# A change to a kernel

A Trainium2 kernel in raw Bass. Each change is traced through the code before it is run; then its result is given, and at the end why.

## The inputs

From the reference program:

~~~python
D_MODEL = 1024
BATCH = 1
SEQ = 512
DEPTH = 2
GRID_W = 64
CTX_LEN = 256
N_MIXERS = 2
HEAD_DIM = 64
NORM_EPS = 1e-6
ATTN_SCALE = HEAD_DIM ** -0.5
A_HEADS = 16
A_KV_HEADS = 4
A_GROUP = A_HEADS // A_KV_HEADS
A_WIDTH = A_HEADS * HEAD_DIM
A_KV_WIDTH = A_KV_HEADS * HEAD_DIM
A_IN = 2 * A_WIDTH + 2 * A_KV_WIDTH
ROPE_THETA = 10000.0
ROPE_AXIS_DIM = HEAD_DIM // 2
ROPE_HALF = ROPE_AXIS_DIM // 2
Q_BLOCK = 128
B_HEADS = 16
B_WIDTH = B_HEADS * HEAD_DIM
B_IN = 4 * B_WIDTH
WIN_R = 8
WIN_C = 16
N_A_LAYERS = (DEPTH + N_MIXERS - 1) // N_MIXERS
N_B_LAYERS = DEPTH // N_MIXERS
DEPTH_2 = 1
M_HEADS = 4
M_HEAD_DIM = 256
M_WIDTH = M_HEADS * M_HEAD_DIM
M_CHUNK = 64
CONV_WIDTH = 4
N_HEADS = 8
N_KV_GROUPS = 2
N_HPG = N_HEADS // N_KV_GROUPS
N_HEAD_DIM = 64
N_WIDTH = N_HEADS * N_HEAD_DIM
N_KV_WIDTH = N_KV_GROUPS * N_HEAD_DIM
CMP_BLOCK = 32
CMP_STRIDE = 16
CMP_HIDDEN = 128
SEL_BLOCK = 64
SEL_TOPK = 16
WINDOW = 512
ROPE_THETA_2 = 500000.0
ROPE_DIM = N_HEAD_DIM // 4
def setup_inputs(seed=0):
    out = dict(first_inputs(seed))
    for name, value in second_inputs(seed + 1).items():
        if name != "x":
            out[name + "_2"] = value
    return out
def setup_inputs(seed=0):
    import zlib
    import numpy as np
    out = dict(_drawn_inputs(seed))
    spreads = {}
    factors = {'ctx': 2.834,
     'norm_g': 8.0,
     'b_mod': 8.0,
     'a_q_norm_g': 8.0,
     'a_k_norm_g': 8.0,
     'b_rpb': 8.0,
     'final_norm_g': 2.75,
     'norm_g_2': 3.229,
     'conv_q_b_2': 64.0,
     'conv_k_b_2': 64.0,
     'b_igate_2': 200.0,
     'mh_norm_g_2': 6.322,
     'cmp_pos_k_2': 8.0,
     'cmp_w1_k_2': 3.198,
     'cmp_w2_k_2': 3.309,
     'cmp_pos_v_2': 7.344,
     'b_nsa_gate_2': 8.0}
    for name, (base, spread) in spreads.items():
        noise = np.random.default_rng([zlib.crc32(name.encode()), seed]).standard_normal(out[name].shape)
        drawn = base * np.exp(spread * noise) if base else spread * noise
        out[name] = __import__('jax').numpy.asarray(drawn.astype(out[name].dtype))
    for name, factor in factors.items():
        out[name] = (out[name] * factor).astype(out[name].dtype)
    return out
~~~

## The kernel

This version passes the check below. Parts that the changes do not touch are left out, as marked.

~~~python
from contextlib import ExitStack
from dataclasses import dataclass
import numpy as np
import concourse.bass as bass
from concourse import mybir
ALU = mybir.AluOpType
ACT = mybir.ActivationFunctionType
AX = mybir.AxisListType
F32 = mybir.dt.float32
I32 = mybir.dt.int32
F32R = mybir.dt.float32r
P = 128
T = 512
LC = 256
NT = T + LC
D = 1024
KC = 8
# ... lines 18 to 24 left out
for _name, _w in (("c", 16), ("g0", 8), ("g1", 8), ("bm0", 24), ("bm1", 24), ("aqg", 1), ("akg", 1),
                  ("fg", 8), ("g2", 8), ("cqw", 32), ("cqb", 8), ("ckw", 32), ("ckb", 8), ("mhg", 8),
# ... lines 27 to 33 left out
for _name, _w in (("id", 128), ("ones", 128), ("tri", 128), ("p1", 128), ("p2", 128), ("blk", 128),
                  ("ind", 2), ("inv", 1), ("pick", 2), ("sel", 512), ("cm", 128), ("cmz", 128)):
    CCOLS[_name] = (_n, _w)
    _n += _w
# ... lines 38 to 46 stand in the diff
        u += [("bz", a - 2)] if a >= 2 else []
        u += [("bqk", 2 * a), ("bqk", 2 * a + 1), ("bv", a)]
    u += [("bz", 2), ("bz", 3)]
    u += [("bout", i) for i in range(4)]
    u += [("gw",)]
    for h in range(4):
        u += [("mq", h), ("mk", h), ("mv", h), ("mo", h), ("mz", h)]
# ... lines 54 to 69 left out
    def by(self, *key):
        c = self.count
        c.n += c.step
        assert self.value.setdefault(key, c.n) == c.n, key
        return c.sem, c.step
# ... lines 75 to 77 left out
    def then_inc(self, sem, step):
        return self
# ... lines 80 to 84 left out
class Waits:
    def __init__(self, eng):
        self.eng, self.passed = eng, {}
    def wait_ge(self, sem, value):
        if value > self.passed.get(id(sem), 0):
            self.passed[id(sem)] = value
            self.eng.wait_ge(sem, value)
# ... lines 92 to 105 left out
    def take(self, user, *release):
        g = self.groups[self.n % len(self.groups)]
        self.n += 1
        self.order.hold(user, g, *(release if isinstance(release[0], list) else [list(release)]))
        return g[0]
def build(nc, wu, vp, cc, cs1, xt, biasb, pos, out):
    ctx = ExitStack()
    with ctx:
# ... lines 114 to 119 left out
        def signal(name, step=1):
            return shared(name, 1, step)[0]
# ... lines 122 to 124 left out
        XX, XC = sb("XX", [P, KC * T]), sb("XC", [P, KC * LC])
        HX, HC = sb("HX", [P, KC * T], F32R), sb("HC", [P, KC * LC], F32R)
        LX, LCt = sb("LX", [P, KC * T], F32R), sb("LC", [P, KC * LC], F32R)
# ... lines 128 to 131 left out
        AR = sb("AR", [P, ASZ])
        class Rows:
            def __init__(self, x, y):
                self.x = x.rearrange("p (k n) -> p k n", k=KC)
                self.y = y.rearrange("p (k n) -> p k n", k=KC)
            def at(self, k, lo, hi):
                assert hi <= T or lo >= T
                return self.x[:, k, lo:hi] if lo < T else self.y[:, k, lo - T:hi - T]
        xT = Rows(XX[:, :], XC[:, :])
        H, L = Rows(HX[:, :], HC[:, :]), Rows(LX[:, :], LCt[:, :])
        class Arena:
            def __init__(self, at=0):
                self.at = at
            def __call__(self, n):
                self.at += n
                assert self.at <= ASZ, self.at
                return AR[:, self.at - n:self.at]
        def v(name, a=0, b=None):
            o, w = VCOLS[name]
            return V[:, o + a:o + (w if b is None else b)]
        def c(name, a=0, b=None):
            o, w = CCOLS[name]
            return C[:, o + a:o + (w if b is None else b)]
        small = [0]
        def smc(n):
            small[0] += n
            assert small[0] <= 640, small[0]
            return sm[:, small[0] - n:small[0]]
        def bank(b, n=512):
            return PS[:, 512 * b:512 * b + n]
# ... lines 162 to 168 left out
        s_proj = signal("projected")
        s_zero, s_silu, s_cs32, s_half = signal("cs32_zero"), signal("silu"), signal("cs32"), signal("half")
        s_modmm, s_mrow, s_modtr, s_mod = signal("mod_sums"), signal("mod_row"), signal("mod_turned"), signal("mod")
        s_sq, s_acc, s_sums, s_var, s_rs = signal("squares"), signal("squares_added"), signal("norm_sums"), signal("norm_var"), signal("norm_rs")
# ... lines 173 to 179 stand in the diff
        s_qsq, s_qraw, s_qsum, s_qvar, s_qrs = (signal("query_" + n) for n in ("squares", "raw", "sums", "var", "rs"))
        s_qrot, s_qsin, s_qcos, s_qrope = (signal("query_" + n) for n in ("rotated", "sin", "cos", "roped"))
        s_tanh, s_gate = signal("gate_tanh"), signal("gate")
        s_score, s_masked, s_max, s_neg, s_exp, s_inv, s_prob = (signal(n) for n in ("scores", "masked", "max", "neg_max", "exp", "inverse", "probs"))
        s_turn, s_turned_act, s_turned_dve, s_pv, s_post = (signal(n) for n in ("probs_turn", "turned_act", "turned_dve", "outputs", "outputs_kept"))
        s_bq, s_bk, s_bv, s_bvx = signal("b_query"), signal("b_key"), signal("b_value"), signal("b_value_cross")
# ... lines 186 to 191 left out
        s_vs, s_vm, s_vh = signal("v_sum"), signal("v_mean"), signal("v_centred")
# ... lines 193 to 205 left out
        plan, before, last = [], {}, {}
        def do(*item):
            plan.append(item)
# ... lines 209 to 216 left out
        def run(g):
            for _ in g:
                pass
# ... lines 220 to 244 left out
        def flush():
            quick[0] = True
            while pieces:
                tick()
            quick[0] = False
        class Unit:
            def __init__(self, *key):
                n = self.n = used[0]
                assert UNITS[n] == key, (UNITS[n], key)
                used[0] += 1
                self.plain = key[0] in PLAIN
                if not self.plain and n not in started:
                    split(n)
                while any(m <= n for m, _ in pieces):
                    tick()
            def done(self, ev, *key):
                unit_end[self.n] = (ev, key)
                if self.plain:
                    load(self.n + 2)
                split_ready()
        def unit_w(n, kk=8):
            return W[:, n % 2, :].rearrange("p (k f) -> p k f", k=kk)
        def pj(key, un, lo, hi, f0, phase, o, ks=range(8)):
# ... lines 268 to 273 left out
        def pjt(key, un, tile, phase, o):
            groups[key] = Group(key, un.n, True, 128 * tile, 128 * tile + 128, 0, 256, phase, o)
            if tile < 4:
                tick()
            for k in range(8):
                do("proj", key, k)
                yield 256 / 100
# ... lines 281 to 284 left out
        def mod_unit(l, u, pr, w, loaded_by, done):
            modps[l, u] = bank(pr.take(("mod", l, u), (s_mod, (l, u))))
# ... lines 287 to 296 left out
        def mod_units(l, us, pr):
            for u in us:
                un = Unit("mod", l, u)
                yield from mod_unit(l, u, pr, unit_w(un.n), (s_w[un.n % 2], (un.n,)), lambda: un.done(s_modmm, l, u))
        def early_unit(n, pr):
            w = early[n % 4].rearrange("p (k f) -> p k f", k=8)
            return mod_unit(0, EARLY[n], pr, w, (s_early[n % 4], (n,)), lambda: None)
        @dataclass
        class Norm:
            acc: object
            sq: list
            parts: tuple
# ... lines 309 to 313 left out
        norms = {}
        rcol, rcol2 = smc(6), smc(6)
        mhalf = smc(12)
        X_ONLY, X_CTX = ((0, 4),), ((0, 4), (4, 6))
        def norm(name, ar, parts, first, source, gain=None, r=None):
            n = 128 * parts[-1][1]
            norms[name] = Norm(ar(n), [ar(n) for _ in range(2)], parts, gain, rcol if r is None else r, first, source, {})
        def norm_sums(name, p, pr):
            norms[name].sums[p] = bank(pr.take(("nsum", name, p), (s_var, (name, p))))
            do("norm_sums", name, p)
        def close(name, p, pr):
            norm_sums(name, p, pr)
            do("norm_rs", name, p)
        dg = [AR[:, 13056 - 128 * (i + 1):13056 - 128 * i] for i in range(4)]
        dg_last, dg_prev, rbout = [None] * 4, {}, {}
        def rbroad(name, p, o):
            rbout[name] = o
            for i in range(*norms[name].parts[p]):
                dg_prev[name, i], dg_last[i % 4] = dg_last[i % 4], (name, i)
                do("rbroad", name, i)
        Rc = AR[:, 17152:17408]
        def part_of(name, i):
            return [lo <= i < hi for lo, hi in norms[name].parts].index(True)
        part_by = {}
        scaled = {}
        def modulate(l, Rb, rb, perm, hb, phase, first):
            a = smc(16).rearrange("p (f j) -> p f j", j=2)
            scaled[l] = (a, Rb, rb, perm, hb, phase, first)
            for k in range(KC):
# ... lines 343 to 346 left out
        def parts(phase, k, j, src, after, by):
            part_by[phase, k, j] = by
            partsrc[phase, k, j] = (src, after)
            do("parts", phase, k, j)
# ... lines 351 to 353 left out
        ONE = ring(*[(i,) for i in range(8)])
        MODS = ring((2,), (3,))
        K4 = [PS[:, 2048:3072], PS[:, 3072:4096]]
        cs = smc(16)
        cs32f = smc(256)
        cs32 = cs32f.rearrange("p (k j) -> p k j", j=32)
        mod = [smc(48).rearrange("p (f j) -> p f j", j=2) for _ in range(2)]
# ... lines 361 to 376 left out
        def keys_rows(j, ks):
            lo, hi = FULL[j]
            for m in range(2):
                run(pj(("ak", m, j), un, lo, hi, 128 * m, "a", K4[m][:, lo:hi], ks))
        for k in range(KC):
# ... lines 382 to 386 left out
        rbroad("a", 0, PS[:, 0:1024])
        for k in range(KC):
# ... lines 389 to 391 left out
        run(first[0])
        run(first[1])
        for m in range(2):
            for j in range(2):
                Order.hold(("ak", m, j), (4 + 2 * m + j,), [(s_kraw, (m,))])
        split(0)
        for n in range(0, 8, 2):
# ... lines 399 to 406 left out
            if n == 0:
                rbroad("a", 1, PS[:, 0:1024])
                do("scale_ctx", 0)
                un = Unit("ak")
# ... lines 411 to 414 left out
            if n < 6:
                run(first[n + 2])
                run(first[n + 3])
# ... lines 418 to 421 left out
        unv = Unit("av")
        un.done(s_proj, "ak", 1, 1)
# ... lines 424 to 429 left out
        PbA = [ar(NT) for _ in range(4)]
        PTbA = [ar(NT) for _ in range(2)]
        st = [smc(12).rearrange("p (i h) -> p i h", i=6) for _ in range(2)]
        C1, S1 = CS[:, 0:T], CS[:, T:2 * T]
        ksq, krr = [tmpS, PbA[0]], [PTbA[0], PTbA[1]]
        qtmp = [PbA[1] if pair == 0 else tmpS for pair in range(8)]
        kss = smc(24)
        for m in range(2):
            do("a_key_raw", m)
        vr = ring((0,), (1,), (2,))
        def values(ss):
            for s in ss:
                o = bank(vr.take(("av", s), (s_av, (s,))))
                run(pjt(("av", s), unv, s, "a", o))
# ... lines 444 to 468 left out
        smx, smn = smc(4), smc(4)
        rsum, rin = smc(8), smc(8)
        BLOCK, PAUSE = -1, -2
# ... lines 472 to 475 left out
        def chain(*gens):
            for g in gens:
                yield from g
        def attention(name, todo, S, TP, Pb, PTb, O, fill, work, after_pv, after_score=None):
# ... lines 480 to 546 left out
            run(fill)
        SA, TA = ring((0, 1, 2, 3)), ring((4,), (5,))
        OA, FA, FX, FC = ring((5,)), ring((6,), (7,)), ring((6,)), ring((7,))
# ... lines 550 to 554 left out
        def query_group(pair, j, pr, between={}):
            if j == 0:
                aun[pair] = Unit("aqz", pair)
            lo, hi = FULL[j]
            o = bank(pr.take(("aq", pair, j), (s_qraw, (pair, j))))
            for k in range(8):
                yield from pj(("aq", pair, j), aun[pair], lo, hi, 0, "a", o, (k,))
                between.get(k, nothing)()
            do("a_query_raw", pair, j)
        def query_sums(pair, pr):
            aqps[pair, "sums"] = bank(pr.take(("aqs", pair), (s_qvar, (pair,))))
            do("a_query_sums", pair)
        def query_turn(pair, pr):
            aqps[pair, "rot"] = bank(pr.take(("aqr", pair), (s_qsin, (pair,))))
            do("a_query_turn", pair)
        def query_rope(pair):
            do("a_query_rope", pair)
            ready_q.add(pair)
        def gate_group(pair, j, pr, between={}):
            lo, hi = FULL[j]
            o = bank(pr.take(("az", pair, j), (s_gate, ("a", pair, j))))
            for k in range(8):
                yield from pj(("az", pair, j), aun[pair], lo, hi, 128, "a", o, (k,))
                between.get(k, nothing)()
            do("a_gate", pair, j)
            if j:
                ready_z.add(pair)
                aun[pair].done(s_proj, "az", pair, 1)
        def steps_a(pair):
            out_ = []
            kv = pair // 2
            for tile in range(6):
                def make(tile=tile):
                    l = [qT[pair % 2][64 * h:64 * h + 64, tile * 128:tile * 128 + 128] for h in range(2)]
                    spans, vs_ = (((0, T, 0), (T, NT, T)), range(6)) if tile < 4 else (((0, LC, T),), (4, 5))
                    qk = [[(a, b, l[h], kd[64 * h:64 * h + 64, kv, at:at + b - a]) for a, b, at in spans] for h in range(2)]
                    need = [(s_kd, (m,)) for m in range(2)] + [(s_qrope, (pair,))]
                    return Step(qk, NT if tile < 4 else LC, need, [[vA[:, s, kv * 64:kv * 64 + 64] for s in vs_]] * 2,
                                [PS[64 * h:64 * h + 64, 2816:2944] for h in range(2)], pair, tile,
                                scale=[st[pair % 2][:, tile, h:h + 1] for h in range(2)], scale_by=(s_qrs, (pair,)))
                out_.append((lambda tile=tile: pair in ready_q and (pair == 7 or tile == 0 or pair in ready_z), make,
                             1.0 if tile < 4 else 0.7))
            return out_
        def posted_a(n):
# ... lines 599 to 602 left out
        def parts_a(k):
            for j, (lo, hi) in enumerate(FULL):
                after = [(s_gated, ("a", j)) if k == 7 else (s_post, ("a", 6 * k + 5)), (s_proj, ("az", 7, 1))]
                parts("o", k, j, zT.at(k, lo, hi), after, "pool" if k % 2 == 0 else "dve")
        def begin_out(name, phase, part, done, pr):
            un = Unit(name, 0)
            led = {(m, 0): bank(pr.take((name, m, 0), (s_res, (name, m, 0)))) for m in (0, 1)}
            for k in range(10):
                if k < 7:
                    yield from until(lambda: k in done)
                    part(k)
                    yield 3 if k not in (1, 2) else PAUSE
                if k >= 3:
                    for m in (0, 1):
                        yield from pj((name, m, 0), un, 0, T, 128 * m, phase, led[m, 0], (k - 3,))
# ... lines 618 to 657 stand in the diff
        values((2,))
        key_work[1]()
        run(query_group(0, 0, vr))
        run(query_group(0, 1, vr))
        key_work[2]()
        values((3,))
# ... lines 664 to 673 stand in the diff
            mod_ = iter(())
            residual[name] = (l, perm)
            for u in range(4):
                if u == 0:
                    un, led = begun[name] if name in begun else (Unit(name, 0), {})
                    for j, (lo, hi) in enumerate(spans):
                        for m in (0, 1):
                            if (m, j) not in led:
                                led[m, j] = bank(LEAD.take((name, m, j), (s_res, (name, m, j))))
                                run(pj((name, m, j), un, lo, hi, 128 * m, phase, led[m, j], range(7)))
                else:
                    un = Unit(name, u)
                for m in (2 * u, 2 * u + 1):
                    for j, (lo, hi) in enumerate(spans):
                        if u == 0:
                            run(pj((name, m, j), un, lo, hi, 128 * m, phase, led[m, j], range(7, 8)))
                        else:
                            o = bank(ONE.take((name, m, j), (s_res, (name, m, j))))
                            run(pj((name, m, j), un, lo, hi, 128 * (m % 2), phase, o))
                        run(mod_)
                        do("residual", name, m, j)
                    for s in stats:
                        for part in range(len(norms[s].parts)):
                            do("square", s, m, part)
                un.done(s_proj, name, 2 * u + 1, len(spans) - 1)
                if u < len(mods):
                    mod_ = mod_units(mods[u][0], mods[u][1:], ONE)
                    next(mod_)
            run(mod_)
# ... lines 703 to 708 left out
        for part in range(2):
            close("b", part, ONE)
        b0 = WIDE.take("RB", (s_scaled, (1, 7)), (s_rc, (1,)))
        RbB = PS[:, 512 * b0:512 * b0 + 1024]
        for part in range(2):
            rbroad("b", part, RbB)
# ... lines 715 to 717 left out
        for k in range(KC):
            if k == 2:
                flush()
# ... lines 721 to 735 left out
        def gen_b(a, pr):
            for m in (2 * a, 2 * a + 1):
                yield from until(lambda: m < 4 or m - 4 in pairs_b)
                un = Unit("bqk", m)
                todo = [(("bq", m), 0, T, 0, (s_bq, (m,))), (("bk", m, 0), 0, T, 128, (s_bk, (m, 0))), (("bk", m, 1), T, NT, 128, (s_bk, (m, 1)))]
                led = [bank(LED.take(g, rel)) for g, lo, hi, f0, rel in todo] if m == 0 else []
                if led:
                    for k in range(8):
                        for o, (g, lo, hi, f0, rel) in zip(led, todo):
                            run(pj(g, un, lo, hi, f0, "b", o, (k,)))
                for z, (g, lo, hi, f0, rel) in enumerate(todo):
                    if not led:
                        yield from pj(g, un, lo, hi, f0, "b", bank(pr.take(g, rel)))
                    do("b_query" if z == 0 else "b_key", *g[1:])
                    yield 3
                un.done(s_proj, "bk", m, 1)
            yield from until(lambda: a < 2 or 2 * a - 3 in pairs_b)
            un = Unit("bv", a)
            for s in range(6):
                o = bank(pr.take(("bv", a, s), (s_bv, (a, s))))
                yield from pjt(("bv", a, s), un, s, "b", o)
# ... lines 757 to 759 left out
            do("b_value_cross", a)
            ready_b.add(a)
            yield 1
        def gen_z(a, pr):
            yield from until(lambda: not a or 2 * a - 1 in gated_b)
            un = Unit("bz", a)
            for m in (2 * a, 2 * a + 1):
                o = bank(pr.take(("bz", m), (s_gate, ("b", m))))
                yield from pj(("bz", m), un, 0, T, 128 * (m % 2), "b", o)
                do("b_gate", m)
# ... lines 770 to 773 left out
        def gated(m):
            if m in gates_b and m in pairs_b:
                do("b_gated", m)
                gated_b.add(m)
        def parts_b(k):
            parts("p", k, 0, zB[:, k, :], [(s_gated, ("b", k)), (s_proj, ("bz", 7))], "pool" if k % 2 == 0 else "dve")
# ... lines 780 to 813 left out
        run(gen_b(0, FB))
        attention("b", [s for a in range(4) for s in steps_b(a)], SB, TB, PbB, PTbB, OB,
                  chain(gen_b(1, FB), gen_z(0, FB), gen_b(2, FB), gen_z(1, FB), gen_b(3, FB), gen_z(2, FB), gen_z(3, FB),
                        begin_out("bout", "p", parts_b, gated_b, FB)), 8 * (3 * (4 * T + 2 * LC + 6 * 256) + 8 * T + 14 * T / 8) / 100 + 7 * 3 + 110,
                  posted_b, scored_b)
        parts_b(7)
        ar = Arena(6144)
# ... lines 821 to 840 stand in the diff
        vh = ar(1024).rearrange("p (j e) -> p j e", j=4)
        so, sz = [ar(T) for _ in range(2)], [ar(T) for _ in range(2)]
        num = [ar(T) for _ in range(2)]
        E = [ar(T) for _ in range(4)]
        dif = [ar(T) for _ in range(2)]
        sqv = [ar(T) for _ in range(2)]
        upad = [ar(T + 4) for _ in range(2)]
        nM, nS = XC[0:4, 1024:1536], XC[0:4, 1536:2048]
        li, lf, ab, Fc, gg = [x[0:4, :] for x in (E[0], E[1], E[2], E[3], dif[0])]
        grow = dif[1]
        gcol = smc(16).rearrange("p (j h) -> p j h", j=4)
        gt = smc(96).rearrange("p (i h g) -> p i h g", i=4, g=3)
        gtf = gt.rearrange("p i h g -> p i (h g)")
        em, vm, vs4 = cs32f[:, 0:16], cs32f[:, 16:20], cs32f[:, 20:24]
        colx = [cs32f[:, 24 + 4 * x:28 + 4 * x] for x in range(2)]
        em3 = em.rearrange("p (j h) -> p j h", j=4)
# ... lines 857 to 859 left out
        H2 = (s_xl_pool, ("h", 7, 0))
        un = Unit("gw")
        gwo = bank(ONE.take("gw", (s_gr, ())))
# ... lines 863 to 868 stand in the diff
            for m in range(2):
                g = (key, hd, m)
                o = bank(ONE.take(g, (s_cp, g)))
                run(pj(g, un, 0, T, 128 * m, "h", o))
# ... lines 873 to 885 left out
        def m_var(hd):
            mps["var", hd] = bank(ONE.take(("mvar", hd), (s_vv, (hd,))))
            do("m_var", hd)
        def m_scale(hd):
            mps["hb", hd] = bank(ONE.take(("mhb", hd), (s_hs, (hd, 1))))
            do("m_scale", hd)
        for hd in range(4):
            conv("mq", hd)
            do_later(hd)
            if hd == 0:
# ... lines 896 to 911 stand in the diff
            do("m_exp", hd)
            for nm_ in ("mo", "mz"):
                un = Unit(nm_, hd)
                for m in range(2):
                    g = (nm_, hd, m)
                    o = bank(ONE.take(g, (s_oth, (hd, m)) if nm_ == "mo" else (s_zg, (hd, m))))
                    run(pj(g, un, 0, T, 128 * m, "h", o))
                    do("m_gate", *g)
                un.done(s_proj, *g)
            for j in range(4):
                mps["qk", hd, j] = bank(ONE.take(("mqk", hd, j), (s_sw, (hd, j))))
                do("m_qk", hd, j)
            for m in range(2):
                mps["num", hd, m] = bank(ONE.take(("mnum", hd, m), (s_num, (hd, m))))
                do("m_num", hd, m)
            do("m_num_sq", hd)
            mps["den", hd] = bank(ONE.take(("mden", hd), (s_dsq, (hd,))))
# ... lines 929 to 942 left out
        rest = ar.at
# ... lines 944 to 953 left out
        def rotate(key, src, by, dst):
            rot[key] = (src, by, dst, bank(ONE.take(("nrot", key), (s_nsin, (key,)))), rotlast[0])
# ... lines 956 to 958 left out
        for u in range(2):
            un = Unit("nq", u)
            for m in (2 * u, 2 * u + 1):
                o = bank(ONE.take(("nq", m), (s_nq, (m,))))
                run(pj(("nq", m), un, 0, T, 128 * (m % 2), "h", o))
# ... lines 964 to 968 left out
        un = Unit("nc")
        for m in range(2):
            o = bank(ONE.take(("nc", m), (s_kx, (m,))))
            run(pj(("nc", m), un, 0, T, 128 * m, "h", o))
# ... lines 973 to 976 left out
        un = Unit("nk")
        for m in range(2):
            o = bank(ONE.take(("nk", m), (s_kr, (m,))))
            run(pj(("nk", m), un, 0, T, 128 * m, "h", o))
# ... lines 981 to 984 left out
        for m in range(2):
            do("n_blocks", m)
            un = Unit("w1" + "kv"[m])
            tick()
            tick()
            w1[m] = (un.n, bank(ONE.take(("w1", m), (s_hid, (m,)))))
            do("n_hidden", m)
            un.done(s_hidp, m)
        w2o = [bank(ONE.take(("w2", 0), (s_kcd, ()))), bank(ONE.take(("w2", 1), (s_vbd, (1, 3))))]
        do("n_cmp_out")
        un = Unit("nv")
        for s in range(4):
            o = bank(ONE.take(("nv", s), (s_nv, (s, 1))))
            run(pjt(("nv", s), un, s, "h", o))
# ... lines 999 to 1003 left out
        cs8, cm8 = smc(8), smc(8)
# ... lines 1005 to 1014 left out
        for u in range(2):
            un = Unit("nz", u)
            for tile in (2 * u, 2 * u + 1):
                o = bank(NZ.take(("nz", tile), (s_nz, (tile,))))
                run(pj(("nz", tile), un, 0, T, 128 * (tile % 2), "h", o))
# ... lines 1020 to 1033 left out
        OC, FC = ring((4,)), ring((5,), (6,), (7,))
        wps = {}
        def gen_c():
            for j in range(4):
                un = Unit("ga", j)
                for m in range(2):
                    g = ("ga", j, m)
                    o = bank(FC.take(g, (s_ga, (j, m))))
                    yield from pj(g, un, 0, T, 128 * m, "h", o)
                    do("x_ga", j, m)
                un.done(s_proj, "ga", j, 1)
                un = Unit("wa", j)
                for m in range(2):
                    tick()
                    wps["wa", j, m] = (un.n, bank(FC.take(("wa", j, m), (s_mg, (j, m)))))
# ... lines 1049 to 1066 left out
        attention("c", [s for pair in range(4) for s in steps_c(pair)], SC, TC, PbC, PTbC, OC, gen_c(), 8 * 8 * (T / 100 + 9), lambda n: None)
        ar = Arena(16 * T + 4 * T)
        sgb = [ar(T) for _ in range(8)]
        for j in range(4):
            un = Unit("gb", j)
            for m in range(2):
                g = ("gb", j, m)
                o = bank(ONE.take(g, (s_gbt, (2 * j + m,))))
                run(pj(g, un, 0, T, 128 * m, "h", o))
                do("x_gb", j, m)
            un.done(s_proj, "gb", j, 1)
        for jj in range(2):
            un = Unit("wb", jj)
            for j in range(2):
                for m in range(2):
                    f = 4 * jj + 2 * j + m
                    tick()
                    wps["wb", f] = (un.n, j, m, bank(ONE.take(("wb", f), (s_mgb, (f,)))))
                    do("x_wb", f)
                    parts("m", f, 0, mg[:, f, :], [(s_sum, (f,)), (s_proj, ("gb", 3, 1))], "pool")
# ... lines 1087 to 1089 left out
        close("e", 0, ONE)
        RE = bank(ONE.take("RE", (s_fin, (7,))))
        rbroad("e", 0, RE)
# ... lines 1093 to 1108 left out
        def tensor(e, w):
            def proj(g, k):
# ... lines 1111 to 1117 left out
                xh, xl = H.at(k, G.lo, G.hi), L.at(k, G.lo, G.hi)
# ... lines 1119 to 1146 left out
            def norm_sums(name, p):
                N = norms[name]
# ... lines 1149 to 1151 left out
                lo, hi = N.parts[p]
# ... lines 1153 to 1155 left out
            def rbroad(name, i):
                if i == 0:
                    free(w, {"a": "RA", "b": "RB", "c": "R1", "d": "R2", "e": "RE"}[name])
                w.wait_ge(*s_dg(name, i))
                e.matmul(rbout[name][:, i * 128:i * 128 + 128], c("ones"), dg[i % 4], start=True, stop=True).then_inc(*s_rb.by(name, i))
# ... lines 1161 to 1167 left out
            def a_key_norm(m):
                w.wait_ge(*s_krs())
                w.wait_ge(*s_kraw(m))
                for i in range(6):
                    for h in range(2):
                        col = kss[:, 12 * m + 2 * i + h:12 * m + 2 * i + h + 1].broadcast_to([P, 64])
                        t = e.matmul(K4[m][64 * h:64 * h + 64, 128 * i:128 * i + 128], col, c("id"), start=True, stop=True)
# ... lines 1175 to 1198 left out
            def turn(name, n, h):
                s = steps[name, n]
                for (q0, m, o, on_act) in s.turn[h]:
                    free(w, ("turn", name, n, h, q0))
                    w.wait_ge(*s_prob(name, n, h))
                    for j in range(m):
                        t = e.transpose(o[:, j * 128:j * 128 + 128], s.pb[h][:, (q0 + j) * 128:(q0 + j) * 128 + 128], c("id"))
# ... lines 1206 to 1332 left out
            def cmp_turn(tile):
                free(w, ("cmpt", tile))
                w.wait_ge(*s_pc(tile, "p"))
                for g in range(2):
                    t = e.transpose(cps["turn", tile][:, 128 * g:128 * g + 128], pc[tile % 2][:, 128 * g:128 * g + 128], c("id"))
# ... lines 1338 to 1355 left out
            program(e, w, dict(proj=proj, mod_mm=mod_mm, mod_tr=mod_tr, norm_sums=norm_sums, rbroad=rbroad, a_key_sums=a_key_sums,
# ... lines 1357 to 1360 left out
        def scalar(e, w):
# ... lines 1362 to 1377 left out
            def square(name, k, p):
                N = norms[name]
                lo, hi = 128 * N.parts[p][0], 128 * N.parts[p][1]
# ... lines 1381 to 1386 left out
                e.activation(o[:, lo:hi], xT.at(k, lo, hi), ACT.Square, scale=scale).then_inc(*s_sq.by(name, k, p))
            def scale_ctx(l):
                a, Rb, rb, perm, hb, phase, first = scaled[l]
                w.wait_ge(*s_rb(rb, 5))
                await_all(w, first)
                e.copy(Rc, Rb[:, T:NT]).then_inc(*s_rc.by(l))
            def scale(l, k):
# ... lines 1394 to 1396 left out
                e.activation(H.at(k, 0, T), hb.at(k, 0, T), ACT.Identity, bias=mod[l][:, k, 0:1]).then_inc(*s_xh.by(phase, k, 0))
            def scale_ctx_k(l, k):
                a, Rb, rb, perm, hb, phase, first = scaled[l]
                w.wait_ge(*s_scaled_ctx(l, k))
                e.copy(H.at(k, T, NT), hb.at(k, T, NT)).then_inc(*s_xh.by(phase, k, 1))
            def parts(phase, k, j):
                src, after = partsrc[phase, k, j]
                lo, hi = FULL[j]
                await_all(w, after)
                e.copy(H.at(k, lo, hi), src).then_inc(*s_xh.by(phase, k, j))
            def a_key_raw(m):
                w.wait_ge(*s_proj("ak", 1, 1))
# ... lines 1409 to 1421 left out
            def a_gate(pair, j):
# ... lines 1423 to 1426 left out
                z = zT.at(pair, lo, hi) if pair < 7 else tmpS[:, lo:hi]
# ... lines 1428 to 1454 left out
            def b_gate(m):
# ... lines 1456 to 1460 left out
            def m_gates():
# ... lines 1462 to 1465 left out
                e.copy(grow[64:96, :], gwo[64:96, 0:T]).then_inc(*s_gr.by())
# ... lines 1467 to 1524 left out
            def m_num_sq(hd):
                for m in range(2):
# ... lines 1527 to 1529 left out
                    e.activation(sqv[m], num[m], ACT.Square).then_inc(*s_nsq.by(hd, m))
# ... lines 1531 to 1575 left out
            program(e, w, dict(silu=silu, split=split, mod_row=mod_row, square=square, scale_ctx=scale_ctx, scale_ctx_k=scale_ctx_k, scale=scale,
                               parts=parts, a_key_raw=a_key_raw, a_key_rope=a_key_rope, a_query_raw=a_query_raw, a_gate=a_gate, score_exp=score_exp,
                               turn=turn, b_query=b_query, b_value=b_value, b_gate=b_gate, m_gates=m_gates, conv=conv, table=table,
# ... lines 1579 to 1581 left out
        def vector(e, w):
# ... lines 1583 to 1596 left out
            def square(name, k, p):
                N = norms[name]
                lo, hi = 128 * N.parts[p][0], 128 * N.parts[p][1]
# ... lines 1600 to 1604 left out
            def norm_rs(name, p):
                N = norms[name]
                lo, hi = N.parts[p]
                w.wait_ge(*s_sums(name, p))
                e.tensor_scalar(N.r[:, lo:hi], N.sums[p][:, 0:hi - lo], 1.0 / D, EPS, ALU.mult, ALU.add).then_inc(*s_var.by(name, p))
            def norm2_rs():
                r1, r2 = norms["c"].r[:, 0:4], norms["d"].r[:, 0:4]
                w.wait_ge(*s_sums("d", 0))
                w.wait_ge(*s_rs("c", 0))
                e.scalar_tensor_tensor(out=r2, in0=norms["d"].sums[0][:, 0:4], scalar=1.0 / D, in1=r1, op0=ALU.mult, op1=ALU.mult).then_inc(*s_var.by("d", 0))
                w.wait_ge(*s_var("d", 0))
                e.tensor_tensor(r2, r2, r1, ALU.mult).then_inc(*s_var.by("d2"))
                w.wait_ge(*s_var("d2"))
                e.tensor_scalar(r2, r2, EPS, None, ALU.add).then_inc(*s_var.by("d3"))
            def rbroad(name, i):
                w.wait_ge(*s_rs(name, part_of(name, i)))
# ... lines 1621 to 1627 stand in the diff
                    w.wait_ge(*s_mod(l, k // 2))
                    w.wait_ge(*s_mod(l, 4 + k // 2))
                    e.tensor_scalar(a[:, k:k + 2, :], mod[l][:, 8 + k:10 + k, :], 1.0, None, ALU.add).then_inc(*s_gain.by(l, k))
                    w.wait_ge(*s_gain(l, k))
# ... lines 1632 to 1634 left out
                w.wait_ge(*s_rb(rb, 3))
                await_all(w, first)
                o, xin, rin = hb.at(k, 0, T), xT.at(k, 0, T), Rb[:, 0:T]
# ... lines 1638 to 1642 left out
            def scale_low(l, k):
                a, Rb, rb, perm, hb, phase, first = scaled[l]
                w.wait_ge(*s_xh(phase, k, 0))
                e.scalar_tensor_tensor(out=L.at(k, 0, T), in0=hb.at(k, 0, T), scalar=mod[l][:, k, 0:1],
                                       in1=H.at(k, 0, T).bitcast(F32), op0=ALU.add, op1=ALU.subtract).then_inc(*s_xl_dve.by(phase, k, 0))
            def parts(phase, k, j):
                if part_by[phase, k, j] == "dve":
                    lo, hi = FULL[j]
                    w.wait_ge(*s_xh(phase, k, j))
                    e.tensor_tensor(L.at(k, lo, hi), partsrc[phase, k, j][0], H.at(k, lo, hi).bitcast(F32), ALU.subtract).then_inc(*s_xl_dve.by(phase, k, j))
# ... lines 1653 to 1655 left out
            def a_value(s):
                w.wait_ge(*s_proj("av", s))
                e.tensor_copy(vA[:, s, :], groups["av", s].out[:, 0:256]).then_inc(*s_av.by(s))
# ... lines 1659 to 1689 left out
            def a_gate(pair, j):
                lo, hi = FULL[j]
                w.wait_ge(*s_tanh("a", pair, j))
                z = zT.at(pair, lo, hi) if pair < 7 else tmpS[:, lo:hi]
                e.scalar_tensor_tensor(out=z, in0=z, scalar=1.0, in1=groups["az", pair, j].out[:, 0:hi - lo], op0=ALU.add, op1=ALU.mult).then_inc(*s_gate.by("a", pair, j))
            def a_last_gate():
                w.wait_ge(*s_post("a", 47))
                w.wait_ge(*s_gate("a", 7, 1))
                for j, (lo, hi) in enumerate(FULL):
                    e.tensor_tensor(zT.at(7, lo, hi), zT.at(7, lo, hi), tmpS[:, lo:hi], ALU.mult).then_inc(*s_gated.by("a", j))
# ... lines 1700 to 1735 left out
            def pv(name, n):
                s = steps[name, n]
                cols = slice(128 * s.tile, 128 * s.tile + 128)
                if name == "a":
                    lo = 128 * s.tile
                    zz = zT.at(s.pair, lo, lo + 128)
# ... lines 1742 to 1756 left out
            def residual_(name, m, j):
                l, perm = residual[name]
                lo, hi = FULL[j]
                yv, xv = groups[name, m, j].out[:, 0:hi - lo], xT.at(m, lo, hi)
# ... lines 1761 to 1768 left out
            def b_key(m, j):
# ... lines 1770 to 1773 left out
            def b_value_cross(a):
# ... lines 1775 to 1780 left out
            def b_gate(m):
                w.wait_ge(*s_tanh("b", m))
                z = zsc[m % 2]
                e.scalar_tensor_tensor(out=z, in0=z, scalar=1.0, in1=groups["bz", m].out, op0=ALU.add, op1=ALU.mult).then_inc(*s_gate.by("b", m))
            def b_gated(m):
# ... lines 1786 to 1797 stand in the diff
                    w.wait_ge(*s_gt1())
                    e.tensor_copy(gcol, o[:, 0:16].rearrange("p (j h) -> p j h", j=4)).then_inc(*s_gc.by())
                if x == "r":
# ... lines 1801 to 1857 left out
            def m_value(hd, s):
                o = groups["mv", hd, s].out
                w.wait_ge(*s_proj("mv", hd, s))
# ... lines 1861 to 1866 left out
                e.tensor_scalar(vh[:, s, :], o[:, 0:256], vm[:, s:s + 1], None, ALU.add).then_inc(*s_vh.by(hd, s))
# ... lines 1868 to 1974 left out
            def final():
                w.wait_ge(*s_rb("e", 3))
                for k in range(KC):
                    e.scalar_tensor_tensor(out=xT.at(k, 0, T), in0=xT.at(k, 0, T), scalar=v("fg2", k, k + 1), in1=RE, op0=ALU.mult, op1=ALU.mult).then_inc(*s_fin.by(k))
            program(e, w, dict(silu=silu, split=split, mod_tr=mod_tr, square=square, norm_rs=norm_rs, norm2_rs=norm2_rs, rbroad=rbroad,
# ... lines 1980 to 1986 stand in the diff
        def gpsimd(e, w):
            def silu():
                e.memset(cs32, 0.0).then_inc(*s_zero.by())
# ... lines 1990 to 1995 left out
            def norm_rs(name, p):
                N = norms[name]
                lo, hi = N.parts[p]
# ... lines 1999 to 2001 left out
            def norm2_rs():
                r2 = norms["d"].r[:, 0:4]
                w.wait_ge(*s_var("d3"))
                e.tensor_tensor(r2, r2, mhalf[:, 0:4], ALU.pow).then_inc(*s_rs.by("d", 0))
            def scale_ctx_k(l, k):
                a, Rb, rb, perm, hb, phase, first = scaled[l]
                h = hb.at(k, T, NT)
                w.wait_ge(*s_rc(l))
                await_all(w, first)
                e.tensor_tensor(h, xT.at(k, T, NT), Rc, ALU.mult).then_inc(*s_normed_ctx.by(l, k))
# ... lines 2012 to 2015 left out
                e.tensor_tensor(L.at(k, T, NT), h, H.at(k, T, NT).bitcast(F32), ALU.subtract).then_inc(*s_xl_pool.by(phase, k, 1))
            def parts(phase, k, j):
                if part_by[phase, k, j] == "pool":
                    lo, hi = FULL[j]
                    w.wait_ge(*s_xh(phase, k, j))
                    e.tensor_tensor(L.at(k, lo, hi), partsrc[phase, k, j][0], H.at(k, lo, hi).bitcast(F32), ALU.subtract).then_inc(*s_xl_pool.by(phase, k, j))
# ... lines 2022 to 2078 left out
            program(e, w, dict(silu=silu, split=split, scale_ctx_k=scale_ctx_k, norm_rs=norm_rs, norm2_rs=norm2_rs, parts=parts, a_key_sums=a_key_sums,
                               a_key_rope=a_key_rope, a_query_sums=a_query_sums, a_query_turn=a_query_turn, score_norm=score_norm, m_gates=m_gates,
                               table=table, m_decay=m_decay, m_exp=m_exp, m_var=m_var, m_scale=m_scale, n_rotate=n_rotate, n_zero=n_zero))
        def sync(e, w):
# ... lines 2083 to 2087 left out
            def context_load():
                e.dma_start(XC[:, :], xt[:, KC * T:]).then_inc(*s_x[2].by(2))
# ... lines 2090 to 2109 left out
            def final():
                for k in range(KC):
                    w.wait_ge(*s_fin(k))
                    e.dma_start(out[:, k * T:(k + 1) * T], xT.at(k, 0, T)).then_inc(*s_out.by(k))
                w.wait_ge(*s_out(KC - 1))
# ... lines 2115 to 2135 left out
def constants():
# ... lines 2137 to 2141 left out
    put("id", np.eye(P, dtype=f))
# ... lines 2143 to 2185 left out
def lay_out(a):
# ... lines 2187 to 2196 left out
    src[("ak",)], src[("av",)] = cols(wa_[:, 1024:1536])
    cut = lambda w, x, y: cols(np.concatenate([w[:, x:x + 128], w[:, y:y + 128]], 1))[0]
    for i in range(8):
        src[("aqz", i)] = cut(wa_, 128 * i, 1536 + 128 * i)
# ... lines 2201 to 2204 left out
    for name, w in (("aout", a["a_w_out"][0]), ("bout", a["b_w_out"][0]), ("bv", wb_[:, 2048:3072]), ("bz", wb_[:, 3072:4096]),
                    ("mq", w2[:, 0:1024]), ("mk", w2[:, 1024:2048]), ("mv", w2[:, 2048:3072]), ("mo", w2[:, 3072:4096]),
# ... lines 2207 to 2230 left out
    put("fg", fm(a["final_norm_g"]))
    put("g2", fm(a["norm_g_2"][0]))
# ... lines 2233 to 2266 left out
def kernel(**inputs):
    import concourse.bacc as _bacc
    from concourse.bass_utils import run_bass_kernel_spmd as _run
# ... lines 2270 to 2280 left out
~~~

## The check

Each version is built for the chip and then run in the instruction-level simulator with its race detector on. The run must end, and the outputs must be finite and agree with the reference within bounds. A version can fail by a data race, a semaphore race, a deadlock, NaN or inf, wrong values, a read of memory that it has not written, or a refusal by the build. The simulator fills memory that was never written with NaN and refuses most reads of bytes that still belong to an earlier tile.

## Change 1, to the kernel above

~~~diff
--- before.py
+++ after.py
@@ -38,9 +38,9 @@
 NCC = _n
 def unit_order():
     m = [("mod", 0, i) for i in range(8, 12)] + [("mod", 1, i) for i in range(12)]
-    u = [("ak",), ("av",), ("aqz", 0), m[0]]
+    u = [("ak",), ("av",), ("aqz", 0)]
     for i in range(1, 8):
-        u += [("aqz", i)] + m[2 * i - 1:2 * i + 1 if i < 6 else 12]
+        u += [("aqz", i)] + (m[2 * i - 2:2 * i] if i < 7 else [])
     for i in range(4):
         u += [("aout", i), m[12 + i]]
     for a in range(4):
@@ -173,7 +173,7 @@
         s_dg, s_rb = signal("rs_diag"), signal("rs_broad")
         s_gain, s_scaled, s_res = signal("mod_gain"), signal("scaled"), signal("residual")
         s_rc, s_normed_ctx, s_scaled_ctx = signal("rs_ctx"), signal("normed_ctx"), signal("scaled_ctx")
-        s_r2 = signal("norm2")
+        s_r2, s_fgg = signal("norm2"), signal("norm2_gain")
         s_ksq, s_kraw, s_ksum, s_kvar, s_krs, s_kb, s_kn = (signal("key_" + n) for n in ("squares", "raw", "sums", "var", "rs", "broad", "normed"))
         s_krot, s_ksin, s_kcos, s_krope, s_kd = (signal("key_" + n) for n in ("rotated", "sin", "cos", "roped", "placed"))
         s_av = signal("values_a")
@@ -618,40 +618,27 @@
             begun[name] = un, led
         begun = {}
         units_, riding = iter(MA[:12]), [iter(())]
-        def ride_mm():
+        def ride_mm(pr=FC):
             for l, u in units_:
-                riding[0] = mod_units(l, (u,), FC)
+                riding[0] = mod_units(l, (u,), pr)
                 next(riding[0])
                 return
+        def ride_mm_x():
+            ride_mm(FX)
         def ride_tr():
             next(riding[0], None)
             riding[0] = iter(())
         def fill_a():
-            yield from gate_group(0, 0, FX, {3: ride_mm, 7: ride_tr})
-            yield PAUSE
-            yield from gate_group(0, 1, FC)
-            yield PAUSE
             for pair in range(1, 8):
                 yield from until(lambda: pair < 2 or pair - 2 in done_a)
                 yield from query_group(pair, 0, FX, {1: ride_mm, 5: ride_tr})
                 yield PAUSE
                 yield from query_group(pair, 1, FC)
                 yield PAUSE
-                if pair < 7:
-                    yield from gate_group(pair, 0, FX, {1: lambda: query_sums(pair, FC), 3: ride_mm, 7: ride_tr})
-                    yield PAUSE
-                    yield from gate_group(pair, 1, FC, {3: lambda: query_turn(pair, FX)})
-                    query_rope(pair)
-                    yield PAUSE
-            query_sums(7, FC)
-            yield PAUSE
-            query_turn(7, FX)
-            yield PAUSE
-            query_rope(7)
-            yield from gate_group(7, 0, FX)
-            yield PAUSE
-            yield from gate_group(7, 1, FC)
-            yield PAUSE
+                yield from gate_group(pair, 0, FX, {1: lambda: query_sums(pair, FC), 3: lambda: query_turn(pair, FC), 6: lambda: query_rope(pair)})
+                yield PAUSE
+                yield from gate_group(pair, 1, FC, {1: ride_mm_x, 6: ride_tr})
+                yield PAUSE
             yield from begin_out("aout", "o", parts_a, done_a, FA)
         values((0, 1))
         key_work[0]()
@@ -664,10 +651,12 @@
         query_sums(0, vr)
         values((4,))
         query_turn(0, vr)
+        run(gate_group(0, 0, vr))
         query_rope(0)
+        run(gate_group(0, 1, vr))
         values((5,))
         unv.done(s_proj, "av", 5)
-        attention("a", [s for pair in range(8) for s in steps_a(pair)], SA, TA, PbA, PTbA, OA, fill_a(), (8 * 15 * (T + LC) + 14 * T) / 100 + 7 * 3, posted_a)
+        attention("a", [s for pair in range(8) for s in steps_a(pair)], SA, TA, PbA, PTbA, OA, fill_a(), (8 * 14 * (T + LC) + 14 * T) / 100 + 5 * 3, posted_a)
         do("a_last_gate")
         residual = {}
         def out_proj(name, l, spans, perm, phase, stats, mods=()):
@@ -821,20 +810,22 @@
         first = [(s_post, ("b", 31)), (s_gated, ("b", 7))]
         norm("c", ar, X_ONLY, first, lambda k, p: [(s_res, ("bout", k, 0))])
         norm("d", ar, X_ONLY, first, lambda k, p: [(s_res, ("bout", k, 0))], "fg", rcol2)
+        fgg = smc(8)
+        do("gain2")
         out_proj("bout", 1, XONLY, True, "p", ["c", "d"])
-        flush()
         ar = Arena()
         hb2 = Rows(ar(4096), ar(2048))
         close("c", 0, ONE)
         norm_sums("d", 0, ONE)
         do("norm2_rs")
-        R1 = bank(ONE.take("R1", (s_r2, ("x", 7))))
-        rbroad("c", 0, R1)
         R2 = bank(ONE.take("R2", (s_r2, ("h", 7))))
         rbroad("d", 0, R2)
+        do("norm2_h", 0)
         for k in range(KC):
-            do("norm2", k)
-            parts("h", k, 0, hb2.at(k, 0, T), [(s_r2, ("h", k))], "pool")
+            if k < KC - 1:
+                do("norm2_h", k + 1)
+            parts("h", k, 0, hb2.at(k, 0, T), [(s_r2, ("h", k))], "pool" if k % 2 else "dve")
+        flush()
         ar = Arena()
         ya = ar(8 * T).rearrange("p (c n) -> p c n", c=8)
         mq, mk = [ar(T) for _ in range(2)], [ar(T) for _ in range(2)]
@@ -863,6 +854,10 @@
         gwu = un.n
         do("m_gates")
         un.done(s_proj, "gw")
+        R1 = bank(ONE.take("R1", (s_r2, ("x", 7))))
+        rbroad("c", 0, R1)
+        for k in range(KC):
+            do("norm2_x", k)
         mps, convs, convn, convlast = {}, {}, [0], [None, None]
         def conv(key, hd):
             un = Unit(key, hd)
@@ -896,16 +891,16 @@
                 do("m_decay")
             conv("mk", hd)
             do_later(hd)
+            un = Unit("mv", hd)
+            for s in range(4):
+                o = bank(ONE.take(("mv", hd, s), (s_vh, (hd, s))))
+                run(pjt(("mv", hd, s), un, s, "h", o))
+                do("m_value", hd, s)
             if hd == 0:
                 for x, ev in (("g", s_gc), ("s", s_em), ("r", s_gb)):
                     mps["gcol", x] = bank(ONE.take(("gcol", x), (ev, ())))
                     do("m_gate_col", x)
                 do("m_gates_done")
-            un = Unit("mv", hd)
-            for s in range(4):
-                o = bank(ONE.take(("mv", hd, s), (s_vh, (hd, s))))
-                run(pjt(("mv", hd, s), un, s, "h", o))
-                do("m_value", hd, s)
             un.done(s_proj, "mv", hd, 3)
             do_later(hd)
             mps["E", hd] = bank(ONE.take(("mE", hd), (s_ee, (hd, 3))))
@@ -1621,7 +1616,11 @@
                 w.wait_ge(*s_c())
                 if dg_prev[name, i]:
                     w.wait_ge(*s_rb(*dg_prev[name, i]))
-                e.tensor_scalar(dg[i % 4], c("id"), norms[name].r[:, i:i + 1], None, ALU.mult).then_inc(*s_dg.by(name, i))
+                r, r1 = norms[name].r[:, i:i + 1], norms["c"].r[:, i:i + 1]
+                if name == "d":
+                    e.tensor_scalar(dg[i % 4], c("id"), r, r1, ALU.mult, ALU.mult).then_inc(*s_dg.by(name, i))
+                else:
+                    e.tensor_scalar(dg[i % 4], c("id"), r, None, ALU.mult).then_inc(*s_dg.by(name, i))
             def scale(l, k):
                 a, Rb, rb, perm, hb, phase, first = scaled[l]
                 if k % 2 == 0:
@@ -1786,12 +1785,16 @@
                 w.wait_ge(*s_gate("b", m))
                 w.wait_ge(*s_post("b", 4 * m + 3))
                 e.tensor_tensor(zB[:, m, :], zB[:, m, :], zsc[m % 2], ALU.mult).then_inc(*s_gated.by("b", m))
-            def norm2(k):
+            def gain2():
+                e.tensor_tensor(fgg, v("fg"), v("g2"), ALU.mult).then_inc(*s_fgg.by())
+            def norm2_h(k):
+                w.wait_ge(*s_rb("d", 3))
+                w.wait_ge(*s_fgg())
+                e.scalar_tensor_tensor(out=hb2.at(k, 0, T), in0=xT.at(k, 0, T), scalar=fgg[:, k:k + 1], in1=R2, op0=ALU.mult, op1=ALU.mult).then_inc(*s_r2.by("h", k))
+            def norm2_x(k):
                 w.wait_ge(*s_rb("c", 3))
+                w.wait_ge(*s_r2("h", k))
                 e.scalar_tensor_tensor(out=xT.at(k, 0, T), in0=xT.at(k, 0, T), scalar=v("fg", k, k + 1), in1=R1, op0=ALU.mult, op1=ALU.mult).then_inc(*s_r2.by("x", k))
-                w.wait_ge(*s_rb("d", 3))
-                w.wait_ge(*s_r2("x", k))
-                e.scalar_tensor_tensor(out=hb2.at(k, 0, T), in0=xT.at(k, 0, T), scalar=v("g2", k, k + 1), in1=R2, op0=ALU.mult, op1=ALU.mult).then_inc(*s_r2.by("h", k))
             def m_gate_col(x):
                 o = mps["gcol", x]
                 if x == "g":
@@ -1980,7 +1983,7 @@
                                scale=scale, scale_low=scale_low, parts=parts, a_key_raw=a_key_raw, a_value=a_value, a_key_sums=a_key_sums,
                                a_key_norm=a_key_norm, a_key_rope=a_key_rope, a_query_raw=a_query_raw, a_query_sums=a_query_sums,
                                a_query_turn=a_query_turn, a_query_rope=a_query_rope, a_gate=a_gate, a_last_gate=a_last_gate, score_max=score_max, score_norm=score_norm, turn=turn, pv=pv,
-                               residual=residual_, b_key=b_key, b_value_cross=b_value_cross, b_gate=b_gate, b_gated=b_gated, norm2=norm2,
+                               residual=residual_, b_key=b_key, b_value_cross=b_value_cross, b_gate=b_gate, b_gated=b_gated, gain2=gain2, norm2_h=norm2_h, norm2_x=norm2_x,
                                m_gate_col=m_gate_col, m_gates_done=m_gates_done, conv=conv, table=table, m_decay=m_decay, m_value=m_value,
                                m_gate=m_gate, m_qk=m_qk, m_den=m_den, m_var=m_var, m_scale=m_scale, n_rotate=n_rotate, n_blocks=n_blocks,
                                n_cmp_out=n_cmp_out, n_value=n_value, cmp=cmp, n_gate=n_gate, x_merge_a=x_merge_a, x_wb=x_wb, final=final))
~~~

### Trace

1. Hunks in order.
 - `unit_order`: the m[0] after `aqz 0` goes; `aqz i` for i = 1..6 is followed by `m[2*i-2:2*i]`. Touches W slots.
 - New signal `s_fgg`.
 - `ride_mm` gets a bank argument; `ride_mm_x` uses FX (bank 6). `fill_a` starts at pair 1, moves sums, turn and rope of a pair into gate group 0, and puts the second mod unit in gate group 1. Banks 6 and 7.
 - Gate group 0 of pair 0 runs before attention on `vr` (banks 0 to 2). The fill estimate changes.
 - `fgg = smc(8)`, `gain2`; `norm2` splits into `norm2_h` (R2, fgg) and a later `norm2_x` (R1); `flush` moves; even "h" parts go to "dve".
 - R1 and `rbroad("c")` move after "gw". The `mv` loop moves before `gcol`.
 - Vector `rbroad` folds r1 into "d"; tables of handlers follow.

2. Unit order against use. The list gives ak 0, av 1, aqz0 2, aqz1 3, m0 4, m1 5, aqz2 6, m2 7, m3 8, and at the end aqz6 18, m10 19, m11 20, aqz7 21, aout0 22. `fill_a` for pair 1 opens `Unit("aqz", 1)`, at k=1 of its query group rides m0, and at k=1 of gate group 1 rides m1. Pairs 1 to 6 give 12 rides, equal to `MA[:12]`. For pair 7 the `for l, u in units_` loop is empty and `next(riding[0], None)` is harmless. `assert UNITS[n] == key` closes, provided MA has the order of m; its definition is left out.

3. W slots: m1 (n=5) shares parity with aqz1 (n=3), still projecting in gate group 1. Is that an overwrite? Non-plain units go through `split(n)`, and only plain units load on `done`. The passing order also had aqz1 followed by two mods before aqz1 ended, with the second at the same parity, so projections already outlive the raw slot. The split destination is left out, but the arrangement of one aqz and two mods is unchanged.

4. `aun[0].done` now comes before `unv.done`, so unit 2 ends before unit 1. Could aqz1 be split over av's halves? `split_ready` is left out. `unit_end` is keyed by n, and a split that consults the previous user finds av absent until `unv.done`. No printed line shows a fault; some risk stays.

5. Riding banks. Pair p: query 0 on bank 6; mod on bank 7 (k=1 to 5), released by `s_mod`; query 1 on bank 7; gate 0 on bank 6; at k=1 sums on bank 7 after `s_qraw(p,1)`; at k=3 turn on bank 7 after `s_qvar(p)`; rope at k=6; gate 1 on bank 7 after `s_qsin(p)`; mod on bank 6 after `s_gate(a,p,0)`, transposed at k=6; query 0 of p+1 on bank 6 after `s_mod`. Is each release emitted earlier in the plan? `a_query_raw(p,1)`, `a_query_sums`, `a_query_turn`, `a_gate(p,0)` and the mod transpose each precede the take that waits on them. Engines follow the plan, so these waits point backwards and form no cycle.

6. Pair 7: `a_gate` writes `tmpS`, which is also `qtmp[7]`. Could tanh overwrite the rope's operand? Rope 7 is emitted at k=6 of gate group 0, before `do("a_gate", 7, 0)`, as before. In the old order bank 6 carried the turn, so gate 0's matmul waited on `s_qsin(7)`; now gate 0 holds bank 6 and does not. That bank wait never covered the later add reading `qtmp`, up to `s_qrope`, so it alone could not have protected the old version. The remaining waits of the scalar `a_gate` are in lines left out. This is the riskiest part of the attention change, with no failure shown.

7. Pair 0 on `vr`: av0 0, av1 1, av2 2, aq00 0, aq01 1, av3 2, sums 0, av4 1, turn 2, gate0 0, gate1 1, av5 2. gate0 waits `s_qvar(0)`, gate1 `s_av(4)`, av5 `s_qsin(0)`. `query_turn(0)` is emitted before gate0, so av5's wait is satisfiable. `ready_z` holds 0 before attention and `pv` uses the gated zT as before.

8. Algebra. Old h = (x·fg·r1)·g2·r2. New h = x·(fg·g2)·(r1·r2): `dg` for "d" is `id*r*r1` and fgg is `v("fg")*v("g2")`. Two [P,1] pointer scalars, both fp32, meet the Trainium skill's rule on VectorE scalar operands that they share a dtype. `norm2_h` has one PSUM input, R2. r1 sits in `rcol` and r2 in `rcol2`; `s_rs("d")` follows `s_rs("c")` through `norm2_rs`, so both are final. `norms["c"]` is looked up for "a" and "b" too: handlers emit after the plan exists, and i=5 fits the six columns. x2 = x·fg·r1 is unchanged.

9. Order of xT. `norm2_x(k)` waits `s_r2("h", k)`, so the old x is read first. Old-x squares finished before the norm sums. Do later users see x2? R1's bank is released by `s_r2("x", 7)`, and the eight-bank ring reuses it within head 0, so PE and everything after it is ordered behind x2.

10. `dg` lies in AR 12544 to 13056. The new arena puts ya 0-4096, mq/mk to 5120, vh to 6144, so/sz to 8192, num to 9216, E to 11264, dif to 12288, sqv to 13312, upad to 14344. So the moved `rbroad("c")` uses bytes of sqv. Does an earlier user collide? Gates use E and dif only. Later sqv writes in `m_num_sq` follow head 0's matmuls, and the TensorE page of the Trainium skill states that matmuls complete in program order, so the `dg` reads are over. `dg_prev` orders "c" behind "d".

11. Even "h" parts on DVE: `parts` handles "dve" with `s_xl_dve.by(phase, k, j)` after `s_xh`. H2 names `s_xl_pool ("h", 7, 0)`; 7 is odd, so pool still increments it. H2 no longer covers DVE's read of hb2 at k=6. Only ya overlaps hb2's first 4096 columns; mq starts at 4096. ya comes from projections, which need all L rows, so it is later. The projection's wait lines are left out; `part_by` already mixes both engines in phases "o" and "p".

12. `fgg`: printed `smc` takes are 6+6+12, 2·16, 16, 256, 2·48, 2·12, 24, 4+4, 8+8, 16, 96, 8+8 = 624 columns. Adding 8 gives 632 against 640. Takes in unprinted lines could exceed this; none is seen. `gain2` writes all 8 columns, and `norm2_h` waits `s_fgg`. V was loaded long before.

13. `mv` before `gcol`: `m_value` writes vs4, vm and vh; `gcol` writes gcol, em and others, at disjoint columns (em 0-16, vm 16-20, vs4 20-24). `un` stays the mv unit until its `done`. The gcol banks are reused eight takes later, past `m_exp`.

14. Moved `flush`: pending split pieces run after the norm2_h steps and before `Unit("gw")`; they wait on loads and finished projections only.

15. No printed line fails. Residual risks: the unseen tmpS guard of step 6, the split bookkeeping of step 4, the column budget of step 12. The riskiest new access is the late `dg`/xT work; it is closed by R1's release on `s_r2("x", 7)` and by PE order. Forecast: the version passes.

Verdict before the run: it passes the check (chance of passing: 79 in 100).

### Result

The version failed with a data race.

~~~text
RaceCondition: Single-core race (core 0)
WRITE(AR) without proper synchronization with prior op WRITE(AR) which is DVE instruction #1070, but this WRITE is only synchronized with DVE instructions through #1065.
Prior Instruction I-14257 : DVE TensorScalarPtr out=[dt.float32@AR_set+12928:[[18432, 128], [1, 128]]] in=[dt.float32@C_set:[[1541, 128], [1, 128]], dt.float32@sm_set:[[640, 128], [1, 1]]] op0=AluOpType.mult reverse0=False op1=AluOpType.bypass reverse1=False apply_transpose=False is_tensor_scalar_addr=False is_scalar_tensor_tensor=False is_tensor_tensor_scan=False negate_second_output=False  update:S[rs_diag]++1
Current Instruction I-11063 : ACT TensorCopy out=[dt.float32@AR_set+1192448:[[18432, 32], [1, 512]]] in=[dt.float32@PS_set+263680:[[4096, 32], [1, 512]]]  update:S[m_set_up_act]++1
~~~

## Trying a fix

The prior write is DVE's `rbroad("c")` into `dg[0]`: AR columns 12928 to 13056, one multiply by `rcol` column 0. The current write is ACT's `grow[64:96, :]` copy: 1192448 = 64·18432 + 12800. `mq` and `mk` hold two tiles each, so `E` ends at 12288, `dif` at 13312, and `grow = dif[1]` covers `dg[0]` and half the diagonals; `dif[0]`, with `gg`, covers the rest. Change 1 moved `rbroad("c", 0, R1)` behind `do("m_gates")`, and DVE waits there for no gate work. The repair must finish diagonals and their reads before the gate projection. Placing "c" before "d" does so: PE order puts them before "gw", and `norm2_h`, hence `H2`, follows them through `s_rb("d", 3)`. A place behind "d" would leave `H2` blind to them.

~~~diff
--- before.py
+++ after.py
@@ -819,4 +819,6 @@
         norm_sums("d", 0, ONE)
         do("norm2_rs")
+        R1 = bank(ONE.take("R1", (s_r2, ("x", 7))))
+        rbroad("c", 0, R1)
         R2 = bank(ONE.take("R2", (s_r2, ("h", 7))))
         rbroad("d", 0, R2)
@@ -855,6 +857,4 @@
         do("m_gates")
         un.done(s_proj, "gw")
-        R1 = bank(ONE.take("R1", (s_r2, ("x", 7))))
-        rbroad("c", 0, R1)
         for k in range(KC):
             do("norm2_x", k)
~~~

PE reads all eight diagonals before the "gw" matmuls, and the gate copy waits for those, so both DVE writes and PE reads of `dg` precede `grow` and `gg`. R1 holds its bank longer, until `norm2_x(7)`, but the ring comes round to it only after that step is in the plan. No space is added. The folded gain, the late `norm2_x` and the attention changes stay. The main risk is another race hidden so far, above all around `tmpS` in pair 7. Chance of passing: 82 in 100.

The patched version passed the check.

The run confirms that the restored order removes the race; no chip ran it. It cures the fault but gives up the late "c" broadcast: `norm2_h` again follows R1's diagonals. "The repair must finish" is too strong, as diagonals in bytes of their own would do. Placed directly behind "d", the writes would precede `H2`; only PE's reads escape it. That the copy waits for "gw" is a guess at left-out lines.

## Why change 1 failed

Two engines' writes to the same bytes need an order, and the Trainium skill's architecture page says engines synchronise only through semaphores. Before, "c" preceded the "h" parts and so the gw projection, which likely ordered the copy behind it. A chip could be harmed: the copy can replace diagonal rows 64 to 95 before the `c("ones")` matmul, spoiling R1 (not run).

The trace in hindsight. Step 10 went wrong. It counted "mq/mk to 5120", although the diff prints `mq, mk = [ar(T) for _ in range(2)], [ar(T) for _ in range(2)]`: four buffers. Every later address was 1024 columns low, so `dg` seemed to meet `sqv`. "Gates use E and dif only" was then used to close the question, when `dif` was the very buffer under `dg`.

Step 10 also checked only later sqv writes against PE reads. It never asked whether DVE could write the diagonal before the gate copy that precedes it in the plan. The printed ACT copy and the waits in DVE's `rbroad` answer that.

Step 15 is false in calling the late `dg` work closed: R1's release and PE order hold back later work and not this copy. The patched version keeps the overlap in addresses and puts the diagonals ahead of the gate work in time, for `gg` in `dif[0]` as well as for `grow`.

To carry over. When scratch at a fixed address is reused later in the plan, recount the arena in elements, including list pairs. Then check each overlapping buffer's reads and writes on other engines, since an engine with no wait may run its later item first.
